# A change to a kernel

A Trainium2 kernel in Tile. Each change is traced through the code before it is run; then its result is given, and at the end why.

## The inputs

From the reference program:

~~~python
D_MODEL = 1024
BATCH = 1
SEQ = 2048
DEPTH = 1
DEC_BATCH = 8
DEC_SEQ = 4
PAST_LEN = 2048
PAGE_SIZE = 128
ATT_HEAD_DIM = 64
ATT_HEADS = (D_MODEL // 2) // ATT_HEAD_DIM
ATT_KV_HEADS = ATT_HEADS // 4
ATT_GROUP = ATT_HEADS // ATT_KV_HEADS
ATT_WIDTH = ATT_HEADS * ATT_HEAD_DIM
WINDOW = 128
NUM_BUCKETS = 32
MAX_DISTANCE = 128
HG_KEY = 128
HG_VAL = 128
HG_HEADS = (D_MODEL // 2) // HG_VAL
HG_WIDTH = HG_HEADS * HG_VAL
HG_FDIM = HG_HEADS * HG_KEY
HG_CHUNK = 64
MIX_WIDTH = ATT_WIDTH + HG_WIDTH
D_FF = ((8 * D_MODEL // 3 + 127) // 128) * 128
CONV_W = 3
RMS_EPS = 1e-6
SPLITS = (ATT_WIDTH, ATT_KV_HEADS * ATT_HEAD_DIM, ATT_KV_HEADS * ATT_HEAD_DIM,
          HG_FDIM, HG_FDIM, HG_WIDTH, HG_WIDTH)
PROJ_WIDTH = sum(SPLITS)
SPLIT_IDX = [sum(SPLITS[:i + 1]) for i in range(len(SPLITS) - 1)]
kernel_name = 'hymba_swa_sink_hgrn2_convffn_step'
_first_inputs = setup_inputs
_narrow_inputs = setup_inputs
~~~

The reference program's inputs, by name, type and shape:

~~~text
x_prompt: float32 [1, 2048, 1024]
x_sample: float32 [8, 4, 1024]
cache_k_win: float32 [1, 8, 128, 2, 64]
cache_v_win: float32 [1, 8, 128, 2, 64]
state_hgrn: float32 [1, 8, 4, 128, 128]
state_conv: float32 [1, 8, 2, 2816]
norm1_g: float32 [1, 1024]
w_in: float32 [1, 1024, 2816]
attn_sinks: float32 [1, 8]
rel_bias: float32 [32, 8]
lb_gamma: float32 [2, 512]
attn_out_g: float32 [1, 512]
hg_out_g: float32 [1, 512]
w_out: float32 [1, 1024, 1024]
norm2_g: float32 [1, 1024]
w_ffn_in: float32 [1, 1024, 5632]
conv_w: float32 [1, 3, 2816]
conv_b: float32 [1, 2816]
w_ffn_out: float32 [1, 2816, 1024]
final_g: float32 [1024]
~~~

## The kernel

This version passes the check below. Parts that the changes do not touch are left out, as marked.

~~~python
from contextlib import ExitStack
import numpy as np
import concourse.bass as bass
import concourse.tile as tile
from concourse import mybir
from concourse._compat import with_exitstack
F32 = mybir.dt.float32
F32R = mybir.dt.float32r
I32 = mybir.dt.int32
AF = mybir.ActivationFunctionType
ALU = mybir.AluOpType
AX = mybir.AxisListType
P = 128
SEQ = 2048
NS = 32
KT = 8
NH = 4
DFF = 2816
NFF = DFF // P
EPS = 1e-6
NEG = -1.0e30
LEVELS = (64, 32, 16, 8, 4, 2)
GROUPS = (2,) * 11
XTRA = 544
TQ = [512, 512, 512, 544]
BLK = [[(0, 512)]] * 3 + [[(0, 272), (272, 272)]]
V_N1, V_N2, V_NF, V_AG, V_HG, V_LB, V_CW, V_CB, V_SK, V_SR = 0, 8, 16, 24, 28, 32, 40, 106, 128, 136
V_N = 137
C_ID, C_SCAN, C_M1 = 0, 128, 672
C_N = 688
@with_exitstack
def hybrid_step(ctx, tc, ins, outs):
# ... lines 33 to 35 left out
    cst = ctx.enter_context(tc.tile_pool(name="cst", bufs=1))
    wp = ctx.enter_context(tc.tile_pool(name="wp", bufs=2))
    xp = ctx.enter_context(tc.tile_pool(name="xp", bufs=1))
    sp = ctx.enter_context(tc.tile_pool(name="sp", bufs=1))
    pg = ctx.enter_context(tc.tile_pool(name="pg", bufs=1, space=bass.MemoryType.PSUM))
    pm = ctx.enter_context(tc.tile_pool(name="pm", bufs=1, space=bass.MemoryType.PSUM))
    dp = ctx.enter_context(tc.tile_pool(name="dp", bufs=1, space=bass.MemoryType.DRAM))
    NX, NA, NB, NL, NG, NM = 49, 8, 6, 4, 3, 5
    def xx(shape, name, dt=F32):
        return xp.tile(shape, dt, tag="xx", name=name, bufs=NX)
    def ta(shape, name, dt=F32):
        return xp.tile(shape, dt, tag="ta", name=name, bufs=NA)
    def tb(shape, name, dt=F32):
        return xp.tile(shape, dt, tag="tb", name=name, bufs=NB)
    def ld(shape, name, dt=F32):
        return xp.tile(shape, dt, tag="ld", name=name, bufs=NL)
    def gbank(shape, name):
        return pg.tile(shape, F32, tag="g", name=name, bufs=NG)
    def mbank(shape, name):
        return pm.tile(shape, F32, tag="m", name=name, bufs=NM)
    def small(shape, name, bufs=4):
        return sp.tile(shape, F32, tag="s_" + name, name=name, bufs=bufs)
    def hilo(src, hi, lo):
        act(hi, src, AF.Copy)
        dve.tensor_tensor(out=lo, in0=src, in1=hi.bitcast(F32), op=ALU.subtract)
    wcount = [0]
    def weight(src, n=1024):
        i = wcount[0]
        wcount[0] += 1
        raw = wp.tile([P, 1024], F32, tag="raw", name=f"wr{i}", bufs=2)
        hi = wp.tile([P, 1024], F32R, tag="hl", name=f"wh{i}", bufs=6)
        lo = wp.tile([P, 1024], F32R, tag="hl", name=f"wl{i}", bufs=6)
        nc.sync.dma_start(raw[:, :n], src)
        hilo(raw[:, :n], hi[:, :n], lo[:, :n])
        return hi, lo
    def gemm(out, terms):
        n = 3 * len(terms)
        i = 0
        for wh, wl, xh, xl in terms:
            for a, b in ((wh, xh), (wh, xl), (wl, xh)):
                nc.tensor.matmul(out, lhsT=a, rhs=b, start=(i == 0), stop=(i == n - 1))
                i += 1
    vec = cst.tile([P, V_N], F32, tag="vec", name="vec")
    nc.sync.dma_start(vec, ins["vec"])
    con = cst.tile([P, C_N], F32, tag="con", name="con")
    nc.sync.dma_start(con, ins["con"])
    ident = con[:, C_ID:C_ID + P]
    reset = con[:, C_SCAN:C_SCAN + XTRA]
    ones = cst.tile([P, P], F32, tag="ones", name="ones")
    nc.gpsimd.memset(ones, 1.0)
    epsc = cst.tile([P, 1], F32, tag="epsc", name="epsc")
    nc.gpsimd.memset(epsc, EPS)
    def pieces(q, w=512):
        return [(0, 512)] + ([(512, NS)] if q == 3 else []) if w == 512 else BLK[q]
    def rms_rstd(acc, q, dim, name, pcs=None):
        r = xx([P, TQ[q]], f"rs_{name}")
        for o, n in (BLK[q] if pcs is None else pcs):
            ps = mbank([P, n], f"ss_{name}")
            nc.tensor.matmul(ps, lhsT=ones, rhs=acc[:, o:o + n], start=True, stop=True)
            act(r[:, o:o + n], ps, AF.Ln, scale=1.0 / dim, bias=epsc)
            act(r[:, o:o + n], r[:, o:o + n], AF.Exp, scale=-0.5)
        return r
    def norm_hilo(q, get, n, goff, dim, name):
        acc = xx([P, TQ[q]], f"acc_{name}")
        act(acc, get(0), AF.Square)
        for k in range(1, n):
            t = tb([P, TQ[q]], f"sq_{name}")
            act(t, get(k), AF.Square)
            dve.tensor_tensor(out=acc, in0=acc, in1=t, op=ALU.add)
        r = rms_rstd(acc, q, dim, name)
        his, los = [], []
        for k in range(n):
            h = ta([P, TQ[q]], f"h_{name}")
            dve.scalar_tensor_tensor(out=h, in0=get(k), scalar=vec[:, goff + k:goff + k + 1], in1=r,
                                     op0=ALU.mult, op1=ALU.mult)
            hi = xx([P, TQ[q]], f"hi_{name}{k}", F32R)
            lo = xx([P, TQ[q]], f"lo_{name}{k}", F32R)
            hilo(h, hi, lo)
            his.append(hi)
            los.append(lo)
        return his, los
    def norm1(q):
        def load(k, alloc=ld):
            t = alloc([P, TQ[q]], f"xr{q}_{k}")
            nc.sync.dma_start(t, ins[f"x{q}"][:, k, :])
            return t
        get = load
        if q == 0:
            raw = [load(k, xx) for k in range(KT)]
            get = raw.__getitem__
        return norm_hilo(q, get, KT, V_N1, 1024, f"n1{q}")
    xn = {0: norm1(0)}
    lmask = cst.tile([P, 64 * 7 + P], I32, tag="lmask", name="lmask")
# ... lines 129 to 135 left out
    scr = dp.tile([8, 384], F32, tag="scr", name="scr")
# ... lines 137 to 141 left out
    bias = []
    for h2 in range(4):
# ... lines 144 to 150 left out
        bt = cst.tile([P, 2, 256], F32, tag=f"bias{h2}", name=f"bias{h2}")
        dve.tensor_copy(bt, bps)
        bias.append(bt)
    def bias_sample():
        bias_s = xx([P, 2, 160], "bias_s")
        sel = [ld([4, 4, P], "sel") for _ in range(2)]
        for z in range(2):
            nc.sync.dma_start(sel[z], ins["sel"][:, 4 * z:4 * z + 4, :])
        sps = mbank([P, 132], "sps")
        for h in range(8):
            nc.tensor.matmul(sps, lhsT=sel[h // 4][:, h % 4, :], rhs=bias[h // 2][0:4, h % 2, 0:132],
                             start=(h == 0), stop=(h == 7))
        for z in range(2):
            act(bias_s[:, z, 0:P], sps[:, 0:P], AF.Copy)
        bnew = xx([P, 4], "bnew")
        dve.tensor_copy(bnew, sps[:, P:132])
        bneg = xx([P, 16], "bneg")
        m1 = con[:, C_M1:C_M1 + 16]
        dve.tensor_scalar(out=bneg, in0=m1, scalar1=-NEG, scalar2=NEG, op0=ALU.mult, op1=ALU.add)
        btmp = xx([P, 16, 4], "btmp")
        dve.tensor_tensor(out=btmp, in0=m1.unsqueeze(2).to_broadcast([P, 16, 4]),
                          in1=bnew.unsqueeze(1).to_broadcast([P, 16, 4]), op=ALU.mult)
        dve.tensor_tensor(out=bias_s[:, :, P:160].rearrange("p z (b t) -> p z b t", t=4),
                          in0=btmp.rearrange("p (z b) t -> p z b t", z=2),
                          in1=bneg.rearrange("p (z b) -> p z b", z=2).unsqueeze(3).to_broadcast([P, 2, 8, 4]), op=ALU.add)
        return bias_s
    lbt = cst.tile([P, 3, NH], F32, tag="lbt", name="lbt")
# ... lines 178 to 192 left out
    ctail = cst.tile([P, NFF, 2], F32, tag="ctail", name="ctail")
    nc.gpsimd.memset(ctail, 0.0)
    cst_s = cst.tile([P, NFF, 8, 2], F32, tag="cst_s", name="cst_s")
    nc.sync.dma_start(cst_s, ins["conv_s"])
    kprev = [None]
    vprev = [None]
    state = [None] * NH
    def attention(q):
        T = TQ[q]
        xh, xl = xn[q]
        kh = xx([P, T], f"kh{q}", F32R)
        kl = xx([P, T], f"kl{q}", F32R)
        vt = xx([P, T], f"vt{q}")
        kraw = xx([P, P + NS], f"kraw{q}") if q == 3 else None
        qsm = xx([P, 4, NS], f"qsm{q}") if q == 3 else None
        qh = [xx([P, T], f"qh{q}{c}", F32R) for c in range(4)]
        ql = [xx([P, T], f"ql{q}{c}", F32R) for c in range(4)]
        for u in range(6):
            wh, wl = weight(ins["w_in"][u])
            wh = wh.rearrange("p (k f) -> p k f", f=P)
            wl = wl.rearrange("p (k f) -> p k f", f=P)
            for o, n in BLK[q]:
                ps = gbank([P, n], "ga")
                gemm(ps, [(wh[:, k, :], wl[:, k, :], xh[k][:, o:o + n], xl[k][:, o:o + n]) for k in range(KT)])
                last = o + n - NS
                if u == 0:
                    hi, lo = kh[:, o:o + n], kl[:, o:o + n]
                    act(hi, ps, AF.Copy)
                    dve.tensor_tensor(out=lo, in0=ps, in1=hi.bitcast(F32), op=ALU.subtract)
                    if q == 3 and o > 0:
                        dve.tensor_copy(kraw, ps[:, n - NS - P:n])
                elif u == 1:
                    act(vt[:, o:o + n], ps, AF.Copy)
                else:
                    c = u - 2
                    hi, lo = qh[c][:, o:o + n], ql[c][:, o:o + n]
                    act(hi, ps, AF.Copy, scale=0.125)
                    dve.scalar_tensor_tensor(out=lo, in0=ps, scalar=0.125, in1=hi.bitcast(F32),
                                             op0=ALU.mult, op1=ALU.subtract)
                    if q == 3 and o > 0:
                        act(qsm[:, c, :], ps[:, n - NS:n], AF.Copy, scale=0.125)
        oat = [xx([P, T], f"oat{q}{c}") for c in range(4)]
        kj = kprev[0]
        if kj is not None:
            for t, s in zip(kj, (kh, kl)):
# ... lines 238 to 240 left out
            nc.tensor.transpose(vtp[:, j, :], vt[:, j * P:(j + 1) * P], ident)
        blocks = []
        for j in range(4):
            v = xx([P, 8, 64], "vpad", F32R)
            dve.memset(v.bitcast(F32), 0.0)
            src = vtp[:, j, :].rearrange("p (a d) -> p a d", a=2)
            act(v[:, 0:4:3, :], src, AF.Copy)
            dve.tensor_tensor(out=v[:, 4:8:3, :], in0=src, in1=v[:, 0:4:3, :].bitcast(F32), op=ALU.subtract)
            blocks.append(v)
        for j in range(4):
# ... lines 251 to 255 left out
                kc = (kh[:, (j - 1) * P:(j + 1) * P], kl[:, (j - 1) * P:(j + 1) * P])
            vb = [vprev[0] if j == 0 else blocks[j - 1], blocks[j]] if has else [blocks[j]]
            qc = slice(j * P, (j + 1) * P)
            ops = mbank([P, 4, P], "ops")
            for kv in range(2):
                r = slice(64 * kv, 64 * kv + 64)
                mx = small([P, 4], "mx")
                pt = []
                for hp in range(2):
                    sps_ = mbank([P, 2, nk], "sps")
                    for c2 in range(2):
                        c = 2 * hp + c2
                        for i, (a, b) in enumerate(((qh, kc[0]), (qh, kc[1]), (ql, kc[0]))):
                            nc.tensor.matmul(sps_[:, c2, :], lhsT=a[c][r, qc], rhs=b[r, :],
                                             start=(i == 0), stop=(i == 2))
                    p_ = ta([P, 2, nk], "pp")
                    h0 = 4 * kv + 2 * hp
# ... lines 273 to 302 left out
                        nc.tensor.matmul(ops.rearrange("p a d -> p (a d)"), lhsT=a, rhs=b.rearrange("p a d -> p (a d)"),
                                         start=(kv == 0 and kb == 0 and i == 0),
                                         stop=(kv == 1 and kb == nk // P - 1 and i == 2))
            for c in range(4):
                act(oat[c][:, qc], ops[:, c, :], AF.Copy)
        if q < 3:
            kprev[0] = tuple(sp.tile([P, 256], F32R, tag="kj", name=f"kj{q}", bufs=4) for _ in range(2))
            for t, s in zip(kprev[0], (kh, kl)):
                dve.tensor_copy(t[:, 0:P], s[:, 384:512].bitcast(F32))
        vprev[0] = blocks[3]
        if q == 3:
            attention_sample(qsm, kraw, vt, oat, bias_sample())
        return norm_hilo(q, oat.__getitem__, 4, V_AG, 512, f"an{q}")
    def attention_sample(qsm, kraw, vt, oat, bias_s):
        nc.sync.dma_start(outs["nkp"], kraw[:, 0:P])
        nc.sync.dma_start(outs["nvp"], vt[:, 384:512])
        nc.sync.dma_start(outs["nks"], kraw[:, P:P + NS])
        nc.sync.dma_start(outs["nvs"], vt[:, 512:544])
        qbd = xx([P, 8, 4, 2, 4], "qbd")
        dve.memset(qbd, 0.0)
        for kv in range(2):
            r = slice(64 * kv, 64 * kv + 64)
            dve.tensor_copy(qbd[r, :, :, kv, :], qsm[r].rearrange("p c (b t) -> p b t c", t=4))
        ck = [None, None]
        cv = [None, None]
        for z in range(2):
# ... lines 329 to 335 left out
        nc.tensor.transpose(vps, vt[:, 512:544], ident)
        vs = xx([NS, P], "vs")
        act(vs, vps, AF.Copy)
        ops = mbank([P, 8, 4, 2, 4], "opss")
        for z in range(2):
            sps_ = mbank([P, 160], "spss")
            for b in range(4):
                lq = qbd[:, 4 * z + b].rearrange("p t v c -> p (t v c)")
                nc.tensor.matmul(sps_[32 * b:32 * b + 32, 0:P], lhsT=lq, rhs=ck[z][:, b, :], start=True, stop=True)
# ... lines 345 to 373 left out
        for kv in range(2):
            r = slice(64 * kv, 64 * kv + 64)
            for c in range(4):
                dve.tensor_copy(oat[c][r, 512:544].rearrange("p (b t) -> p b t", t=4), ops[r, :, :, kv, c])
    def hgrn_values(q):
        xh, xl = xn[q]
        vh = [xx([P, 512], f"vh{q}{j}") for j in range(4)]
        if q == 3:
            vh.append(xx([NS, 512], "vhs"))
        for g in range(2):
            ws = []
            for kh in range(2):
                a, b = weight(ins["w_in"][6 + 2 * g + kh])
                ws.append((a.rearrange("p (k f) -> p k f", f=256), b.rearrange("p (k f) -> p k f", f=256)))
            for j, v in enumerate(vh):
                m = P if j < 4 else NS
                c = slice(j * P, j * P + m)
                ps = gbank([m, 256], "gv")
                gemm(ps, [(xh[k][:, c], xl[k][:, c], ws[k // 4][0][:, k % 4, :], ws[k // 4][1][:, k % 4, :])
                          for k in range(KT)])
                act(v[:, 256 * g:256 * g + 256], ps, AF.Copy)
        return vh
    def proj(q, u, name):
        xh, xl = xn[q]
        wh, wl = weight(ins["w_in"][u])
        wh = wh.rearrange("p (k f) -> p k f", f=P)
        wl = wl.rearrange("p (k f) -> p k f", f=P)
        for o, n in BLK[q]:
            ps = gbank([P, n], name)
            gemm(ps, [(wh[:, k, :], wl[:, k, :], xh[k][:, o:o + n], xl[k][:, o:o + n]) for k in range(KT)])
            yield o, n, ps
    def bview(t, b, w=512):
        return t[:, :w].rearrange("p (n two b) -> p n two b", two=2, b=b)
    def hgrn_head(q, h, vh):
        T = TQ[q]
        lbc, oml, nml = lbt[:, 0, h:h + 1], lbt[:, 1, h:h + 1], lbt[:, 2, h:h + 1]
        sg = xx([P, T], "sg")
        qs = xx([P, T], "qs")
        for o, n, ps in proj(q, 10 + 2 * h, "gf"):
            act(sg[:, o:o + n], ps, AF.Sigmoid)
        for o, n, ps in proj(q, 11 + 2 * h, "gq"):
            act(qs[:, o:o + n], ps, AF.Sigmoid)
            dve.tensor_tensor(out=qs[:, o:o + n], in0=ps, in1=qs[:, o:o + n], op=ALU.mult)
        cb = xx([P, T], "cb")
        act(cb, sg, AF.Ln, scale=oml, bias=lbc)
        dve.tensor_tensor_scan(out=cb, data0=reset[:, :T], data1=cb, initial=0.0, op0=ALU.mult, op1=ALU.add)
        qf = xx([P, T // 2], "qf")
        dve.tensor_scalar(out=qf, in0=sg[:, 1:T:2], scalar1=oml, scalar2=lbc, op0=ALU.mult, op1=ALU.add)
        dve.tensor_tensor(out=qf, in0=qf, in1=qs[:, 1:T:2], op=ALU.mult)
        kk = sg
        dve.tensor_scalar(out=kk, in0=sg, scalar1=nml, scalar2=oml, op0=ALU.mult, op1=ALU.add)
        A = xx([P, 4, P], "amat")
        dve.memset(A, 0.0)
        for li, b in enumerate(LEVELS):
            e = tb([P, 512], "lev")
            ev, cv_, qv, kv_ = bview(e, b), bview(cb, b), bview(qs, b), bview(kk, b)
# ... lines 430 to 432 left out
            act(ev[:, :, 0, :], ev[:, :, 0, :], AF.Exp, scale=-1.0)
            dve.tensor_tensor(out=ev[:, :, 1, :], in0=ev[:, :, 1, :], in1=qv[:, :, 1, :], op=ALU.mult)
            dve.tensor_tensor(out=ev[:, :, 0, :], in0=ev[:, :, 0, :], in1=kv_[:, :, 0, :], op=ALU.mult)
            ps = mbank([P, 4, 64], "lps")
            for c in range(4):
                ec = e[:, c * P:(c + 1) * P]
                nc.tensor.matmul(ps[:, c, :], lhsT=ec, rhs=bview(ec, b, P)[:, :, 1, :], start=True, stop=True)
            m = lmask[:, 64 * li:64 * li + 64].rearrange("p (n b) -> p n b", b=b)
            dve.copy_predicated(out=A.rearrange("p c (n two b) -> p c n two b", two=2, b=b)[:, :, :, 1, :],
                                mask=m.unsqueeze(1).to_broadcast([P, 4, 64 // b, b]),
                                data=ps.rearrange("p c (n b) -> p c n b", b=b))
        ps = mbank([P, 4, 64], "lps1")
        for c in range(4):
            nc.tensor.matmul(ps[:, c, :], lhsT=kk[:, c * P:(c + 1) * P], rhs=qf[:, c * 64:c * 64 + 64], start=True, stop=True)
        dve.copy_predicated(out=A[:, :, 1:P:2], mask=lmask[:, 384:448].unsqueeze(1).to_broadcast([P, 4, 64]), data=ps)
        ps = mbank([P, 4, P], "lps0")
        for c in range(4):
            nc.tensor.matmul(ps[:, c, :], lhsT=kk[:, c * P:(c + 1) * P], rhs=qs[:, c * P:(c + 1) * P], start=True, stop=True)
        dve.copy_predicated(out=A, mask=lmask[:, 448:448 + P].unsqueeze(1).to_broadcast([P, 4, P]), data=ps)
        cb4 = cb[:, :512].rearrange("p (c t) -> p c t", t=P)
        ke = xx([P, T], "ke")
# ... lines 454 to 463 left out
        ebl = small([P, 12], "ebl")
# ... lines 465 to 467 left out
        qe = xx([P, T], "qe")
# ... lines 469 to 476 left out
        hv = slice(h * P, (h + 1) * P)
        for c in range(4):
            nc.tensor.matmul(ups[:, c, :], lhsT=kt[:, c, :], rhs=vh[c][:, hv], start=True, stop=True)
        ops = mbank([P, 4, P], "oph")
        for c in range(4):
            S = state[h]
            nc.tensor.matmul(ops[:, c, :], lhsT=vh[c][:, hv], rhs=A[:, c, :], start=True, stop=S is None)
            Sn = sp.tile([P, P], F32, tag="S", name=f"S{h}", bufs=10)
            if S is None:
                dve.tensor_copy(Sn, ups[:, c, :])
            else:
# ... lines 488 to 492 left out
        pcs = [(0, 512)]
        if q == 3:
            nc.sync.dma_start(outs["nsp"][:, h, :], state[h])
            ops_s = hgrn_sample(h, kk, qs, qf, cb, ke, qe, ebl, vh[4])
            act(osq[:, 512:544], ops_s, AF.Square)
            pcs.append((512, NS))
        r = rms_rstd(osq, q, 128, f"hn{q}{h}", pcs)
        oh = xx([P, T], "oh")
        dve.tensor_tensor(out=oh[:, :512], in0=ops.rearrange("p c t -> p (c t)"), in1=r[:, :512], op=ALU.mult)
        if q == 3:
            dve.tensor_tensor(out=oh[:, 512:544], in0=ops_s, in1=r[:, 512:544], op=ALU.mult)
        return oh
    def hgrn_sample(h, kk, qs, qf, cb, ke, qe, ebl, vs):
        w = slice(512, 544)
        hv = slice(h * P, (h + 1) * P)
        e = xx([P, NS], "levs")
        ev, cv_ = bview(e, 2, NS), bview(cb[:, w], 2, NS)
        dve.tensor_tensor(out=ev, in0=cv_, in1=cv_[:, :, 0:1, 1:2].to_broadcast([P, 8, 2, 2]), op=ALU.subtract)
        act(ev[:, :, 1, :], ev[:, :, 1, :], AF.Exp)
        act(ev[:, :, 0, :], ev[:, :, 0, :], AF.Exp, scale=-1.0)
        dve.tensor_tensor(out=ev[:, :, 1, :], in0=ev[:, :, 1, :], in1=bview(qs[:, w], 2, NS)[:, :, 1, :], op=ALU.mult)
        dve.tensor_tensor(out=ev[:, :, 0, :], in0=ev[:, :, 0, :], in1=bview(kk[:, w], 2, NS)[:, :, 0, :], op=ALU.mult)
        ps = mbank([NS, 64], "lpss")
        nc.tensor.matmul(ps[:, 0:16], lhsT=e, rhs=ev[:, :, 1, :], start=True, stop=True)
        nc.tensor.matmul(ps[:, 16:32], lhsT=kk[:, w], rhs=qf[:, 256:272], start=True, stop=True)
        nc.tensor.matmul(ps[:, 32:64], lhsT=kk[:, w], rhs=qs[:, w], start=True, stop=True)
        A = xx([NS, NS], "amats")
        dve.memset(A, 0.0)
        dve.copy_predicated(out=bview(A, 2, NS)[:, :, 1, :], mask=lmask[0:NS, 320:336].rearrange("p (n b) -> p n b", b=2),
                            data=ps[:, 0:16].rearrange("p (n b) -> p n b", b=2))
        dve.copy_predicated(out=A[:, 1:NS:2], mask=lmask[0:NS, 384:400], data=ps[:, 16:32])
        dve.copy_predicated(out=A, mask=lmask[0:NS, 448:480], data=ps[:, 32:64])
        ktp = mbank([NS, P], "ktps")
        nc.tensor.transpose(ktp, ke[:, w], ident)
        kt = xx([NS, P], "kts")
        act(kt, ktp, AF.Copy)
        s0 = [ld([P, 4, P], "s0") for _ in range(2)]
        ops_s = mbank([P, NS], "ophs")
        nc.tensor.matmul(ops_s, lhsT=vs[:, hv], rhs=A, start=True, stop=False)
        for z in range(2):
            nc.sync.dma_start(s0[z], ins["st"][:, h, 4 * z:4 * z + 4, :])
            for b in range(4):
                bb = 4 * z + b
                nc.tensor.matmul(ops_s[:, 4 * bb:4 * bb + 4], lhsT=s0[z][:, b, :],
                                 rhs=qe[:, 512 + 4 * bb:516 + 4 * bb], start=False, stop=(bb == 7))
        for z in range(2):
            vm = xx([NS, 4, P], "vm")
            dve.tensor_tensor(out=vm, in0=vs[:, hv].unsqueeze(1).to_broadcast([NS, 4, P]),
                              in1=bm[:, 4 * z:4 * z + 4].unsqueeze(2).to_broadcast([NS, 4, P]), op=ALU.mult)
            ups = mbank([P, 4, P], "upss")
            nc.tensor.matmul(ups.rearrange("p b v -> p (b v)"), lhsT=kt, rhs=vm.rearrange("p b v -> p (b v)"),
                             start=True, stop=True)
            for b in range(4):
                dve.scalar_tensor_tensor(out=s0[z][:, b, :], in0=s0[z][:, b, :], scalar=ebl[:, 4 + 4 * z + b:5 + 4 * z + b],
                                         in1=ups[:, b, :], op0=ALU.mult, op1=ALU.add)
            nc.sync.dma_start(outs["nss"][:, h, 4 * z:4 * z + 4, :], s0[z])
        return ops_s
    bm = cst.tile([NS, 8], F32, tag="bm", name="bm")
    nc.sync.dma_start(bm, ins["bm"])
    def gate(q, h, oh):
        T = TQ[q]
        t = ta([P, T], "gt")
        for o, n, ps in proj(q, 18 + h, "gg"):
            act(t[:, o:o + n], ps, AF.Sigmoid)
            dve.scalar_tensor_tensor(out=t[:, o:o + n], in0=ps, scalar=vec[:, V_HG + h:V_HG + h + 1],
                                     in1=t[:, o:o + n], op0=ALU.mult, op1=ALU.mult)
        dve.tensor_tensor(out=t, in0=t, in1=oh, op=ALU.mult)
        hi = xx([P, T], f"mh{q}{h}", F32R)
        lo = xx([P, T], f"ml{q}{h}", F32R)
        hilo(t, hi, lo)
        return hi, lo
    def mixer(q):
        an = attention(q)
        vh = hgrn_values(q)
        oh = [hgrn_head(q, h, vh) for h in range(NH)]
        gt = [gate(q, h, oh[h]) for h in range(NH)]
        return an[0] + [g[0] for g in gt], an[1] + [g[1] for g in gt]
    x1 = {}
    def mixer_out(q, mix):
        t = [xx([P, TQ[q]], f"x1_{q}{u}") for u in range(KT)]
        mh, ml = mix
        for u in range(KT):
            xr = ld([P, TQ[q]], f"xo{q}_{u}")
            nc.sync.dma_start(xr, ins[f"x{q}"][:, u, :])
            wh, wl = weight(ins["w_out"][u])
            wh = wh.rearrange("p (k f) -> p k f", f=P)
            wl = wl.rearrange("p (k f) -> p k f", f=P)
            for o, n in BLK[q]:
                ps = gbank([P, n], "go")
                gemm(ps, [(wh[:, k, :], wl[:, k, :], mh[k][:, o:o + n], ml[k][:, o:o + n]) for k in range(KT)])
                dve.tensor_tensor(out=t[u][:, o:o + n], in0=xr[:, o:o + n], in1=ps, op=ALU.add)
        x1[q] = t
    def norm2(q):
        return norm_hilo(q, x1[q].__getitem__, KT, V_N2, 1024, f"n2{q}")
    def ffn_chunk(qs, x2, j):
        wa = weight(ins["w_fi"][2 * j])
        wg = weight(ins["w_fi"][2 * j + 1])
        wa = [w.rearrange("p (k f) -> p k f", f=P) for w in wa]
        wg = [w.rearrange("p (k f) -> p k f", f=P) for w in wg]
        tap = [vec[:, V_CW + 22 * i + j:V_CW + 22 * i + j + 1] for i in range(3)]
        cb = vec[:, V_CB + j:V_CB + j + 1]
        ys = []
        for q in qs:
            xh, xl = x2[q]
            T = TQ[q]
            W = 562 if q == 3 else 514
            a = tb([P, W], "fa")
            act(a[:, 0:2], ctail[:, j, :], AF.Copy)
            if q == 3:
                asv = a[:, 514:562].rearrange("p (b t) -> p b t", t=6)
                act(asv[:, :, 0:2], cst_s[:, j, :, :], AF.Copy)
            for o, n in BLK[q]:
                ps = gbank([P, n], "fpa")
                gemm(ps, [(wa[0][:, k, :], wa[1][:, k, :], xh[k][:, o:o + n], xl[k][:, o:o + n]) for k in range(KT)])
                m = min(n, 512 - o)
                act(a[:, 2 + o:2 + o + m], ps[:, 0:m], AF.Copy)
                if m < n:
                    act(asv[:, :, 2:6], ps[:, m:n].rearrange("p (b t) -> p b t", t=4), AF.Copy)
            act(ctail[:, j, :], a[:, 512:514], AF.Copy)
            if q == 3:
                act(cst_s[:, j], asv[:, :, 4:6], AF.Copy)
            s = tb([P, W - 2], "fs")
            act(s, a[:, 2:W], AF.Identity, scale=tap[2], bias=cb)
            dve.scalar_tensor_tensor(out=s, in0=a[:, 1:W - 1], scalar=tap[1], in1=s, op0=ALU.mult, op1=ALU.add)
            dve.scalar_tensor_tensor(out=s, in0=a[:, 0:W - 2], scalar=tap[0], in1=s, op0=ALU.mult, op1=ALU.add)
            act(s, s, AF.Silu)
            y = tb([P, T], "fy")
            for o, n in BLK[q]:
                ps = gbank([P, n], "fpg")
                gemm(ps, [(wg[0][:, k, :], wg[1][:, k, :], xh[k][:, o:o + n], xl[k][:, o:o + n]) for k in range(KT)])
                m = min(n, 512 - o)
                dve.tensor_tensor(out=y[:, o:o + m], in0=s[:, o:o + m], in1=ps[:, 0:m], op=ALU.mult)
                if m < n:
                    dve.tensor_tensor(out=y[:, 512:544].rearrange("p (b t) -> p b t", t=4),
                                      in0=s[:, 512:560].rearrange("p (b t) -> p b t", t=6)[:, :, 2:6],
                                      in1=ps[:, m:n].rearrange("p (b t) -> p b t", t=4), op=ALU.mult)
            yt = ta
            hi = yt([P, T], "fyh", F32R)
            lo = yt([P, T], "fyl", F32R)
            hilo(y, hi, lo)
            ys.append((hi, lo))
        return ys
    def ffn_out(qs, gi, ys):
        G = len(ys)
        for v in range(4):
            wh, wl = weight(ins[f"w_fo{gi}"][v], 256 * G)
            wh = wh[:, :256 * G].rearrange("p (j f) -> p j f", f=256)
            wl = wl[:, :256 * G].rearrange("p (j f) -> p j f", f=256)
            for qi, q in enumerate(qs):
                for u2 in range(2):
                    f = slice(u2 * P, u2 * P + P)
                    for o, n in BLK[q]:
                        ps = mbank([P, n], "fpo")
                        gemm(ps, [(wh[:, j, f], wl[:, j, f], ys[j][qi][0][:, o:o + n], ys[j][qi][1][:, o:o + n])
                                  for j in range(G)])
                        t = x1[q][2 * v + u2][:, o:o + n]
                        dve.tensor_tensor(out=t, in0=t, in1=ps, op=ALU.add)
    def final(q):
        x = x1[q]
        T = TQ[q]
        acc = xx([P, T], "facc")
        act(acc, x[0], AF.Square)
        for k in range(1, KT):
            t = tb([P, T], "fsq")
            act(t, x[k], AF.Square)
            dve.tensor_tensor(out=acc, in0=acc, in1=t, op=ALU.add)
        r = rms_rstd(acc, q, 1024, f"fin{q}")
        for k in range(KT):
            dve.scalar_tensor_tensor(out=x[k], in0=x[k], scalar=vec[:, V_NF + k:V_NF + k + 1], in1=r,
                                     op0=ALU.mult, op1=ALU.mult)
            nc.sync.dma_start(outs[f"y{q}"][:, k, :], x[k])
    for half in range(2):
        qa, qb = 2 * half, 2 * half + 1
        mix = mixer(qa)
        xn[qb] = norm1(qb)
        mixer_out(qa, mix)
        mix = mixer(qb)
        x2 = {qa: norm2(qa)}
        mixer_out(qb, mix)
        x2[qb] = norm2(qb)
        qs = (qa, qb)
        j = 0
        for gi, G in enumerate(GROUPS):
            ys = []
            for _ in range(G):
                ys.append(ffn_chunk(qs, x2, j))
                j += 1
            if gi == len(GROUPS) - 1 and half == 0:
                xn[2] = norm1(2)
            ffn_out(qs, gi, ys)
        for q in qs:
            final(q)
    nc.sync.dma_start(outs["ncp"], ctail)
    nc.sync.dma_start(outs["ncs"], cst_s)
def _buckets(n):
    n = np.maximum(n, 0)
    nf = np.maximum(n, 1).astype(np.float32)
    large = 16 + (np.log(nf / np.float32(16)) / np.float32(np.log(8.0)) * np.float32(16)).astype(np.int32)
    return np.where(n < 16, n, np.minimum(large, 31))
# ... lines 692 to 694 left out
    reset = np.ones(XTRA, np.float32)
# ... lines 696 to 720 left out
    return con, lm, onehot.astype(np.float32), msk, sel, bm, np.ascontiguousarray(np.eye(P, dtype=np.float32)[::-1])
def _tile_k(w):
    k = w.shape[0] // P
    return w.reshape(k, P, w.shape[1]).transpose(1, 0, 2).reshape(P, -1)
def _layout(i):
# ... lines 726 to 731 left out
    qa = [np.concatenate([w[:, 64 * c:64 * c + 64], w[:, 256 + 64 * c:320 + 64 * c]], 1) for c in range(4)]
    units = [_tile_k(w[:, 512:640]), _tile_k(w[:, 640:768])] + [_tile_k(t) for t in qa]
    qh, fh, ih, gh = (w[:, 768 + 512 * j:1280 + 512 * j] for j in range(4))
# ... lines 735 to 761 left out
    def col(v):
        return v.reshape(-1, P).T
    cw = i["conv_w"][0]
    lb = i["lb_gamma"]
    a["vec"] = np.ascontiguousarray(np.concatenate(
        [col(i["norm1_g"][0]), col(i["norm2_g"][0]), col(i["final_g"]), agp, col(i["hg_out_g"][0]),
         col(lb[0]), col(lb[1]), col(cw[0]), col(cw[1]), col(cw[2]), col(i["conv_b"][0]),
         np.broadcast_to(sink[None, :], (P, 8)), np.tile(sink, 16)[:, None]], 1))
# ... lines 770 to 778 left out
OUTS = {
# ... lines 780 to 786 left out
    def kv(t):
        return t.T.reshape(1, 1, P, 2, 64)
    def kvs(c, n):
        return np.concatenate([c, n.T.reshape(8, 4, P)], 1).reshape(1, 8, P, 2, 64)
# ... lines 791 to 798 left out
def kernel(**inputs):
# ... lines 800 to 803 left out
    ins = {n: nc.dram_tensor("in_" + n, a.shape, mybir.dt.from_np(a.dtype), kind="ExternalInput").ap()
           for n, a in arrays.items()}
    outs = {n: nc.dram_tensor("out_" + n, s, F32, kind="ExternalOutput").ap() for n, s in OUTS.items()}
# ... lines 807 to 811 left out
    return tuple(np.ascontiguousarray(t, dtype=np.float32) for t in res)
~~~

## The check

Each version is built for the chip and then run in the instruction-level simulator with its race detector on. The run must end, and the outputs must be finite and agree with the reference within bounds. A version can fail by a data race, a semaphore race, a deadlock, NaN or inf, wrong values, a read of memory that it has not written, or a refusal by the build. The simulator fills memory that was never written with NaN and refuses most reads of bytes that still belong to an earlier tile. Tile gives a tile its slot at its first write; tiles of one tag take their slots in the order in which the code first writes them, while other ready work may be reordered; a deadlock over slots is found when the kernel is built. The race detector takes semaphore waits and drains, with what follows from them, as order. Queue order serves between TensorE's matmuls and transposes, except in the row-tile case below; on another engine it does not order a compute instruction's write after an earlier compute instruction's read, whatever the distance. It also counts as data races, when nothing orders them, two engines on one PSUM bank and 32-partition quadrant, reads included; two matmuls from different row tiles of one tiling mode into one bank and quadrant; and two Pool instructions in which different Q7 cores both read or both write the same 16 partitions, the cores being counted from each operand's start partition. A wait on an engine's compute instruction covers its earlier compute instructions. Most reads of SBUF or PSUM bytes last written under another tensor's name are refused, padding included.

## Change 1, to the kernel above

~~~diff
--- before.py
+++ after.py
@@ -40,7 +40,7 @@
     pg = ctx.enter_context(tc.tile_pool(name="pg", bufs=1, space=bass.MemoryType.PSUM))
     pm = ctx.enter_context(tc.tile_pool(name="pm", bufs=1, space=bass.MemoryType.PSUM))
     dp = ctx.enter_context(tc.tile_pool(name="dp", bufs=1, space=bass.MemoryType.DRAM))
-    NX, NA, NB, NL, NG, NM = 49, 8, 6, 4, 3, 5
+    NX, NA, NB, NL = 48, 8, 6, 4
     def xx(shape, name, dt=F32):
         return xp.tile(shape, dt, tag="xx", name=name, bufs=NX)
     def ta(shape, name, dt=F32):
@@ -50,9 +50,13 @@
     def ld(shape, name, dt=F32):
         return xp.tile(shape, dt, tag="ld", name=name, bufs=NL)
     def gbank(shape, name):
-        return pg.tile(shape, F32, tag="g", name=name, bufs=NG)
+        return pg.tile(shape, F32, tag="g", name=name, bufs=2)
+    def sbank(shape, name):
+        return pm.tile(shape, F32, tag="s", name=name, bufs=2)
+    def obank(shape, name):
+        return pm.tile(shape, F32, tag="o", name=name, bufs=2)
     def mbank(shape, name):
-        return pm.tile(shape, F32, tag="m", name=name, bufs=NM)
+        return pm.tile(shape, F32, tag="m", name=name, bufs=2)
     def small(shape, name, bufs=4):
         return sp.tile(shape, F32, tag="s_" + name, name=name, bufs=bufs)
     def hilo(src, hi, lo):
@@ -88,7 +92,7 @@
     def pieces(q, w=512):
         return [(0, 512)] + ([(512, NS)] if q == 3 else []) if w == 512 else BLK[q]
     def rms_rstd(acc, q, dim, name, pcs=None):
-        r = xx([P, TQ[q]], f"rs_{name}")
+        r = (tb if pcs is None else xx)([P, TQ[q]], f"rs_{name}")
         for o, n in (BLK[q] if pcs is None else pcs):
             ps = mbank([P, n], f"ss_{name}")
             nc.tensor.matmul(ps, lhsT=ones, rhs=acc[:, o:o + n], start=True, stop=True)
@@ -96,7 +100,7 @@
             act(r[:, o:o + n], r[:, o:o + n], AF.Exp, scale=-0.5)
         return r
     def norm_hilo(q, get, n, goff, dim, name):
-        acc = xx([P, TQ[q]], f"acc_{name}")
+        acc = tb([P, TQ[q]], f"acc_{name}")
         act(acc, get(0), AF.Square)
         for k in range(1, n):
             t = tb([P, TQ[q]], f"sq_{name}")
@@ -195,6 +199,9 @@
     cst_s = cst.tile([P, NFF, 8, 2], F32, tag="cst_s", name="cst_s")
     nc.sync.dma_start(cst_s, ins["conv_s"])
     kprev = [None]
+    gate_ins = [None]
+    fi = [0]
+    silu_ins = [None]
     vprev = [None]
     state = [None] * NH
     def attention(q):
@@ -204,9 +211,7 @@
         kl = xx([P, T], f"kl{q}", F32R)
         vt = xx([P, T], f"vt{q}")
         kraw = xx([P, P + NS], f"kraw{q}") if q == 3 else None
-        qsm = xx([P, 4, NS], f"qsm{q}") if q == 3 else None
-        qh = [xx([P, T], f"qh{q}{c}", F32R) for c in range(4)]
-        ql = [xx([P, T], f"ql{q}{c}", F32R) for c in range(4)]
+        qo = xp.tile([P, 4, T], F32, tag="qo", name=f"qo{q}", bufs=1)
         for u in range(6):
             wh, wl = weight(ins["w_in"][u])
             wh = wh.rearrange("p (k f) -> p k f", f=P)
@@ -217,21 +222,15 @@
                 last = o + n - NS
                 if u == 0:
                     hi, lo = kh[:, o:o + n], kl[:, o:o + n]
-                    act(hi, ps, AF.Copy)
-                    dve.tensor_tensor(out=lo, in0=ps, in1=hi.bitcast(F32), op=ALU.subtract)
+                    kact = act(hi, ps, AF.Copy)
+                    kins = dve.tensor_tensor(out=lo, in0=ps, in1=hi.bitcast(F32), op=ALU.subtract)
                     if q == 3 and o > 0:
                         dve.tensor_copy(kraw, ps[:, n - NS - P:n])
                 elif u == 1:
                     act(vt[:, o:o + n], ps, AF.Copy)
                 else:
                     c = u - 2
-                    hi, lo = qh[c][:, o:o + n], ql[c][:, o:o + n]
-                    act(hi, ps, AF.Copy, scale=0.125)
-                    dve.scalar_tensor_tensor(out=lo, in0=ps, scalar=0.125, in1=hi.bitcast(F32),
-                                             op0=ALU.mult, op1=ALU.subtract)
-                    if q == 3 and o > 0:
-                        act(qsm[:, c, :], ps[:, n - NS:n], AF.Copy, scale=0.125)
-        oat = [xx([P, T], f"oat{q}{c}") for c in range(4)]
+                    act(qo[:, c, o:o + n], ps, AF.Copy, scale=0.125)
         kj = kprev[0]
         if kj is not None:
             for t, s in zip(kj, (kh, kl)):
@@ -242,7 +241,8 @@
         blocks = []
         for j in range(4):
             v = xx([P, 8, 64], "vpad", F32R)
-            dve.memset(v.bitcast(F32), 0.0)
+            with tc.issue_after(kins.ins):
+                dve.memset(v.bitcast(F32), 0.0)
             src = vtp[:, j, :].rearrange("p (a d) -> p a d", a=2)
             act(v[:, 0:4:3, :], src, AF.Copy)
             dve.tensor_tensor(out=v[:, 4:8:3, :], in0=src, in1=v[:, 0:4:3, :].bitcast(F32), op=ALU.subtract)
@@ -256,17 +256,20 @@
                 kc = (kh[:, (j - 1) * P:(j + 1) * P], kl[:, (j - 1) * P:(j + 1) * P])
             vb = [vprev[0] if j == 0 else blocks[j - 1], blocks[j]] if has else [blocks[j]]
             qc = slice(j * P, (j + 1) * P)
-            ops = mbank([P, 4, P], "ops")
+            qh = tb([P, 4, P], "qh", F32R)
+            ql = tb([P, 4, P], "ql", F32R)
+            hilo(qo[:, :, qc], qh, ql)
+            ops = obank([P, 4, P], "ops")
             for kv in range(2):
                 r = slice(64 * kv, 64 * kv + 64)
                 mx = small([P, 4], "mx")
                 pt = []
                 for hp in range(2):
-                    sps_ = mbank([P, 2, nk], "sps")
+                    sps_ = sbank([P, 2, nk], "sps")
                     for c2 in range(2):
                         c = 2 * hp + c2
                         for i, (a, b) in enumerate(((qh, kc[0]), (qh, kc[1]), (ql, kc[0]))):
-                            nc.tensor.matmul(sps_[:, c2, :], lhsT=a[c][r, qc], rhs=b[r, :],
+                            nc.tensor.matmul(sps_[:, c2, :], lhsT=a[r, c, :], rhs=b[r, :],
                                              start=(i == 0), stop=(i == 2))
                     p_ = ta([P, 2, nk], "pp")
                     h0 = 4 * kv + 2 * hp
@@ -303,26 +306,28 @@
                         nc.tensor.matmul(ops.rearrange("p a d -> p (a d)"), lhsT=a, rhs=b.rearrange("p a d -> p (a d)"),
                                          start=(kv == 0 and kb == 0 and i == 0),
                                          stop=(kv == 1 and kb == nk // P - 1 and i == 2))
-            for c in range(4):
-                act(oat[c][:, qc], ops[:, c, :], AF.Copy)
+            act(qo[:, :, qc], ops, AF.Copy)
         if q < 3:
-            kprev[0] = tuple(sp.tile([P, 256], F32R, tag="kj", name=f"kj{q}", bufs=4) for _ in range(2))
+            kprev[0] = tuple(sp.tile([P, 256], F32R, tag="kj", name=f"kj{q}", bufs=2) for _ in range(2))
             for t, s in zip(kprev[0], (kh, kl)):
                 dve.tensor_copy(t[:, 0:P], s[:, 384:512].bitcast(F32))
         vprev[0] = blocks[3]
         if q == 3:
-            attention_sample(qsm, kraw, vt, oat, bias_sample())
-        return norm_hilo(q, oat.__getitem__, 4, V_AG, 512, f"an{q}")
-    def attention_sample(qsm, kraw, vt, oat, bias_s):
+            with tc.issue_after(kins.ins), tc.issue_after(kact.ins):
+                bias_s = bias_sample()
+            attention_sample(qo, kraw, vt, bias_s, kins)
+        return norm_hilo(q, lambda c: qo[:, c, :], 4, V_AG, 512, f"an{q}")
+    def attention_sample(qo, kraw, vt, bias_s, kins):
         nc.sync.dma_start(outs["nkp"], kraw[:, 0:P])
         nc.sync.dma_start(outs["nvp"], vt[:, 384:512])
         nc.sync.dma_start(outs["nks"], kraw[:, P:P + NS])
         nc.sync.dma_start(outs["nvs"], vt[:, 512:544])
         qbd = xx([P, 8, 4, 2, 4], "qbd")
-        dve.memset(qbd, 0.0)
+        with tc.issue_after(kins.ins):
+            dve.memset(qbd, 0.0)
         for kv in range(2):
             r = slice(64 * kv, 64 * kv + 64)
-            dve.tensor_copy(qbd[r, :, :, kv, :], qsm[r].rearrange("p c (b t) -> p b t c", t=4))
+            dve.tensor_copy(qbd[r, :, :, kv, :], qo[r, :, 512:544].rearrange("p c (b t) -> p b t c", t=4))
         ck = [None, None]
         cv = [None, None]
         for z in range(2):
@@ -336,9 +341,9 @@
         nc.tensor.transpose(vps, vt[:, 512:544], ident)
         vs = xx([NS, P], "vs")
         act(vs, vps, AF.Copy)
-        ops = mbank([P, 8, 4, 2, 4], "opss")
+        ops = obank([P, 8, 4, 2, 4], "opss")
         for z in range(2):
-            sps_ = mbank([P, 160], "spss")
+            sps_ = sbank([P, 160], "spss")
             for b in range(4):
                 lq = qbd[:, 4 * z + b].rearrange("p t v c -> p (t v c)")
                 nc.tensor.matmul(sps_[32 * b:32 * b + 32, 0:P], lhsT=lq, rhs=ck[z][:, b, :], start=True, stop=True)
@@ -374,7 +379,7 @@
         for kv in range(2):
             r = slice(64 * kv, 64 * kv + 64)
             for c in range(4):
-                dve.tensor_copy(oat[c][r, 512:544].rearrange("p (b t) -> p b t", t=4), ops[r, :, :, kv, c])
+                dve.tensor_copy(qo[r, c, 512:544].rearrange("p (b t) -> p b t", t=4), ops[r, :, :, kv, c])
     def hgrn_values(q):
         xh, xl = xn[q]
         vh = [xx([P, 512], f"vh{q}{j}") for j in range(4)]
@@ -410,20 +415,21 @@
         sg = xx([P, T], "sg")
         qs = xx([P, T], "qs")
         for o, n, ps in proj(q, 10 + 2 * h, "gf"):
-            act(sg[:, o:o + n], ps, AF.Sigmoid)
+            gate_ins[0] = act(sg[:, o:o + n], ps, AF.Sigmoid)
         for o, n, ps in proj(q, 11 + 2 * h, "gq"):
             act(qs[:, o:o + n], ps, AF.Sigmoid)
             dve.tensor_tensor(out=qs[:, o:o + n], in0=ps, in1=qs[:, o:o + n], op=ALU.mult)
         cb = xx([P, T], "cb")
         act(cb, sg, AF.Ln, scale=oml, bias=lbc)
-        dve.tensor_tensor_scan(out=cb, data0=reset[:, :T], data1=cb, initial=0.0, op0=ALU.mult, op1=ALU.add)
+        scan = dve.tensor_tensor_scan(out=cb, data0=reset[:, :T], data1=cb, initial=0.0, op0=ALU.mult, op1=ALU.add)
         qf = xx([P, T // 2], "qf")
         dve.tensor_scalar(out=qf, in0=sg[:, 1:T:2], scalar1=oml, scalar2=lbc, op0=ALU.mult, op1=ALU.add)
         dve.tensor_tensor(out=qf, in0=qf, in1=qs[:, 1:T:2], op=ALU.mult)
         kk = sg
         dve.tensor_scalar(out=kk, in0=sg, scalar1=nml, scalar2=oml, op0=ALU.mult, op1=ALU.add)
         A = xx([P, 4, P], "amat")
-        dve.memset(A, 0.0)
+        with tc.issue_after(scan.ins):
+            dve.memset(A, 0.0)
         for li, b in enumerate(LEVELS):
             e = tb([P, 512], "lev")
             ev, cv_, qv, kv_ = bview(e, b), bview(cb, b), bview(qs, b), bview(kk, b)
@@ -433,7 +439,7 @@
             act(ev[:, :, 0, :], ev[:, :, 0, :], AF.Exp, scale=-1.0)
             dve.tensor_tensor(out=ev[:, :, 1, :], in0=ev[:, :, 1, :], in1=qv[:, :, 1, :], op=ALU.mult)
             dve.tensor_tensor(out=ev[:, :, 0, :], in0=ev[:, :, 0, :], in1=kv_[:, :, 0, :], op=ALU.mult)
-            ps = mbank([P, 4, 64], "lps")
+            ps = sbank([P, 4, 64], "lps")
             for c in range(4):
                 ec = e[:, c * P:(c + 1) * P]
                 nc.tensor.matmul(ps[:, c, :], lhsT=ec, rhs=bview(ec, b, P)[:, :, 1, :], start=True, stop=True)
@@ -441,11 +447,11 @@
             dve.copy_predicated(out=A.rearrange("p c (n two b) -> p c n two b", two=2, b=b)[:, :, :, 1, :],
                                 mask=m.unsqueeze(1).to_broadcast([P, 4, 64 // b, b]),
                                 data=ps.rearrange("p c (n b) -> p c n b", b=b))
-        ps = mbank([P, 4, 64], "lps1")
+        ps = sbank([P, 4, 64], "lps1")
         for c in range(4):
             nc.tensor.matmul(ps[:, c, :], lhsT=kk[:, c * P:(c + 1) * P], rhs=qf[:, c * 64:c * 64 + 64], start=True, stop=True)
         dve.copy_predicated(out=A[:, :, 1:P:2], mask=lmask[:, 384:448].unsqueeze(1).to_broadcast([P, 4, 64]), data=ps)
-        ps = mbank([P, 4, P], "lps0")
+        ps = sbank([P, 4, P], "lps0")
         for c in range(4):
             nc.tensor.matmul(ps[:, c, :], lhsT=kk[:, c * P:(c + 1) * P], rhs=qs[:, c * P:(c + 1) * P], start=True, stop=True)
         dve.copy_predicated(out=A, mask=lmask[:, 448:448 + P].unsqueeze(1).to_broadcast([P, 4, P]), data=ps)
@@ -477,11 +483,11 @@
         hv = slice(h * P, (h + 1) * P)
         for c in range(4):
             nc.tensor.matmul(ups[:, c, :], lhsT=kt[:, c, :], rhs=vh[c][:, hv], start=True, stop=True)
-        ops = mbank([P, 4, P], "oph")
+        ops = obank([P, 4, P], "oph")
         for c in range(4):
             S = state[h]
             nc.tensor.matmul(ops[:, c, :], lhsT=vh[c][:, hv], rhs=A[:, c, :], start=True, stop=S is None)
-            Sn = sp.tile([P, P], F32, tag="S", name=f"S{h}", bufs=10)
+            Sn = sp.tile([P, P], F32, tag="S", name=f"S{h}", bufs=8)
             if S is None:
                 dve.tensor_copy(Sn, ups[:, c, :])
             else:
@@ -493,7 +499,7 @@
         pcs = [(0, 512)]
         if q == 3:
             nc.sync.dma_start(outs["nsp"][:, h, :], state[h])
-            ops_s = hgrn_sample(h, kk, qs, qf, cb, ke, qe, ebl, vh[4])
+            ops_s = hgrn_sample(h, kk, qs, qf, cb, ke, qe, ebl, vh[4], scan)
             act(osq[:, 512:544], ops_s, AF.Square)
             pcs.append((512, NS))
         r = rms_rstd(osq, q, 128, f"hn{q}{h}", pcs)
@@ -502,7 +508,7 @@
         if q == 3:
             dve.tensor_tensor(out=oh[:, 512:544], in0=ops_s, in1=r[:, 512:544], op=ALU.mult)
         return oh
-    def hgrn_sample(h, kk, qs, qf, cb, ke, qe, ebl, vs):
+    def hgrn_sample(h, kk, qs, qf, cb, ke, qe, ebl, vs, scan):
         w = slice(512, 544)
         hv = slice(h * P, (h + 1) * P)
         e = xx([P, NS], "levs")
@@ -517,7 +523,8 @@
         nc.tensor.matmul(ps[:, 16:32], lhsT=kk[:, w], rhs=qf[:, 256:272], start=True, stop=True)
         nc.tensor.matmul(ps[:, 32:64], lhsT=kk[:, w], rhs=qs[:, w], start=True, stop=True)
         A = xx([NS, NS], "amats")
-        dve.memset(A, 0.0)
+        with tc.issue_after(scan.ins):
+            dve.memset(A, 0.0)
         dve.copy_predicated(out=bview(A, 2, NS)[:, :, 1, :], mask=lmask[0:NS, 320:336].rearrange("p (n b) -> p n b", b=2),
                             data=ps[:, 0:16].rearrange("p (n b) -> p n b", b=2))
         dve.copy_predicated(out=A[:, 1:NS:2], mask=lmask[0:NS, 384:400], data=ps[:, 16:32])
@@ -527,7 +534,7 @@
         kt = xx([NS, P], "kts")
         act(kt, ktp, AF.Copy)
         s0 = [ld([P, 4, P], "s0") for _ in range(2)]
-        ops_s = mbank([P, NS], "ophs")
+        ops_s = obank([P, NS], "ophs")
         nc.tensor.matmul(ops_s, lhsT=vs[:, hv], rhs=A, start=True, stop=False)
         for z in range(2):
             nc.sync.dma_start(s0[z], ins["st"][:, h, 4 * z:4 * z + 4, :])
@@ -595,12 +602,13 @@
         for q in qs:
             xh, xl = x2[q]
             T = TQ[q]
-            W = 562 if q == 3 else 514
-            a = tb([P, W], "fa")
+            a = tb([P, 514], "fa")
             act(a[:, 0:2], ctail[:, j, :], AF.Copy)
+            parts = [(a[:, 0:512], a[:, 1:513], a[:, 2:514])]
             if q == 3:
-                asv = a[:, 514:562].rearrange("p (b t) -> p b t", t=6)
+                asv = small([P, 8, 6], "fas", 2)
                 act(asv[:, :, 0:2], cst_s[:, j, :, :], AF.Copy)
+                parts.append((asv[:, :, 0:4], asv[:, :, 1:5], asv[:, :, 2:6]))
             for o, n in BLK[q]:
                 ps = gbank([P, n], "fpa")
                 gemm(ps, [(wa[0][:, k, :], wa[1][:, k, :], xh[k][:, o:o + n], xl[k][:, o:o + n]) for k in range(KT)])
@@ -611,21 +619,18 @@
             act(ctail[:, j, :], a[:, 512:514], AF.Copy)
             if q == 3:
                 act(cst_s[:, j], asv[:, :, 4:6], AF.Copy)
-            s = tb([P, W - 2], "fs")
-            act(s, a[:, 2:W], AF.Identity, scale=tap[2], bias=cb)
-            dve.scalar_tensor_tensor(out=s, in0=a[:, 1:W - 1], scalar=tap[1], in1=s, op0=ALU.mult, op1=ALU.add)
-            dve.scalar_tensor_tensor(out=s, in0=a[:, 0:W - 2], scalar=tap[0], in1=s, op0=ALU.mult, op1=ALU.add)
-            act(s, s, AF.Silu)
+            s = tb([P, T], "fs")
+            outs_ = [s[:, 0:512], s[:, 512:T].rearrange("p (b t) -> p b t", t=4)]
+            for (a0, a1, a2), so in zip(parts, outs_):
+                act(so, a2, AF.Identity, scale=tap[2], bias=cb)
+                dve.scalar_tensor_tensor(out=so, in0=a1, scalar=tap[1], in1=so, op0=ALU.mult, op1=ALU.add)
+                dve.scalar_tensor_tensor(out=so, in0=a0, scalar=tap[0], in1=so, op0=ALU.mult, op1=ALU.add)
+            silu_ins[0] = act(s, s, AF.Silu)
             y = tb([P, T], "fy")
             for o, n in BLK[q]:
                 ps = gbank([P, n], "fpg")
                 gemm(ps, [(wg[0][:, k, :], wg[1][:, k, :], xh[k][:, o:o + n], xl[k][:, o:o + n]) for k in range(KT)])
-                m = min(n, 512 - o)
-                dve.tensor_tensor(out=y[:, o:o + m], in0=s[:, o:o + m], in1=ps[:, 0:m], op=ALU.mult)
-                if m < n:
-                    dve.tensor_tensor(out=y[:, 512:544].rearrange("p (b t) -> p b t", t=4),
-                                      in0=s[:, 512:560].rearrange("p (b t) -> p b t", t=6)[:, :, 2:6],
-                                      in1=ps[:, m:n].rearrange("p (b t) -> p b t", t=4), op=ALU.mult)
+                dve.tensor_tensor(out=y[:, o:o + n], in0=s[:, o:o + n], in1=ps, op=ALU.mult)
             yt = ta
             hi = yt([P, T], "fyh", F32R)
             lo = yt([P, T], "fyl", F32R)
@@ -642,7 +647,8 @@
                 for u2 in range(2):
                     f = slice(u2 * P, u2 * P + P)
                     for o, n in BLK[q]:
-                        ps = mbank([P, n], "fpo")
+                        fi[0] += 1
+                        ps = (sbank, obank, mbank)[fi[0] % 3]([P, n], "fpo")
                         gemm(ps, [(wh[:, j, f], wl[:, j, f], ys[j][qi][0][:, o:o + n], ys[j][qi][1][:, o:o + n])
                                   for j in range(G)])
                         t = x1[q][2 * v + u2][:, o:o + n]
@@ -650,7 +656,7 @@
     def final(q):
         x = x1[q]
         T = TQ[q]
-        acc = xx([P, T], "facc")
+        acc = tb([P, T], "facc")
         act(acc, x[0], AF.Square)
         for k in range(1, KT):
             t = tb([P, T], "fsq")
@@ -664,10 +670,12 @@
     for half in range(2):
         qa, qb = 2 * half, 2 * half + 1
         mix = mixer(qa)
-        xn[qb] = norm1(qb)
+        with tc.issue_after(gate_ins[0].ins):
+            xn[qb] = norm1(qb)
         mixer_out(qa, mix)
         mix = mixer(qb)
-        x2 = {qa: norm2(qa)}
+        with tc.issue_after(gate_ins[0].ins):
+            x2 = {qa: norm2(qa)}
         mixer_out(qb, mix)
         x2[qb] = norm2(qb)
         qs = (qa, qb)
@@ -678,7 +686,8 @@
                 ys.append(ffn_chunk(qs, x2, j))
                 j += 1
             if gi == len(GROUPS) - 1 and half == 0:
-                xn[2] = norm1(2)
+                with tc.issue_after(silu_ins[0].ins):
+                    xn[2] = norm1(2)
             ffn_out(qs, gi, ys)
         for q in qs:
             final(q)
~~~

### Trace

1. The diff, hunk by hunk.
   - Pools: tag `xx` goes from 49 to 48 slots. PSUM tags become `g`, `s`, `o`, `m`, two banks each.
   - `rms_rstd` without `pcs`, and `acc` in `norm_hilo` and `final`, move from `xx` to `tb` (6 slots).
   - New handles: `gate_ins`, `silu_ins`, `fi`, `kins`, `kact`, `scan`.
   - Attention: `qh`, `ql`, `qsm`, `oat` become one tile `qo` [P,4,T]; per-block `qh`/`ql` are in `tb`. The score bank is in `s`, the output bank in `o`.
   - `issue_after` goes around memsets, `bias_sample`, `norm1`, `norm2`.
   - `kj` drops from 4 to 2 slots, `S` from 10 to 8.
   - HGRN: `lps*` to `s`, `oph` and `ophs` to `o`.
   - FFN: `fa` is 514 wide, the sample part goes to `fas`, `fs` is T wide, and `fpo` rotates over three tags.

2. PSUM count. 2+2+2+2 = 8 banks of 2 KiB. The largest shapes, such as [P,4,P] = 512 columns, fit a bank. The total is exactly the eight that exist, and two live tiles never share one.

3. SBUF growth. `xx` is 48·2176 = 104448 against 49·2176 = 106624, and `qo` adds 4·544·4 = 8704. `kj` gives back 2·1024, `S` 2·512, and `tb` 6·(2272−2176) = 576, while `fas` adds 2·192 = 384. Net growth is −2176+8704−2048−1024−576+384 = 3264 bytes. The visible tags sum to about 207680 bytes of about 212,800. Left-out lines keep the total from being formed, so no refusal can be claimed here.

4. `qo`: who writes first? `act(qo[:, c, o:o + n], ps, AF.Copy, scale=0.125)` covers all c for u=2..5 and all of T. Block j then reads `qo[:, :, qc]` through `hilo`, and `act(qo[:, :, qc], ops, AF.Copy)` overwrites that slice. Could that destroy queries still needed? The scores use `qh`/`ql`, which are copies, and later blocks use other columns. Sample columns 512:544 are read into `qbd` before the final `dve.tensor_copy(qo[r, c, 512:544]...)`. The slices are tracked dependencies, so the overwrite is ordered.

5. `tb`, 6 slots. In a norm: `acc`, rotating `sq`, then `r`, with at most about three needed at once. In attention: `qh` and `ql` per block, released after the scores. In the FFN: `fa`, `fs`, `fy` per q, each consumed within the chunk. Nothing holds a `tb` tile across a phase, so six suffice.

6. `kj` with 2 slots. The pair from q is last read in attention of q+1, and the new pair is first written after that attention's blocks. Its releases depend on nothing later. `S` with 8 holds old and new state for four heads, which is enough.

7. `issue_after` edges. Each names an instruction traced earlier on ACT or DVE, so edges run forward in program order. `gate_ins[0]` is set in `hgrn_head` before the first use, and `silu_ins[0]` in `ffn_chunk` before `norm1(2)`. No backward edge appears. The alias `act` is defined in unseen lines; whether it returns the instruction is not shown.

8. FFN. For q<3, `s[:, 512:T].rearrange(...)` names an empty slice that `zip` then drops. What the builder does on an empty view is not shown. For q=3, columns 0:512 come from `a` and 512:544 from `asv` (4 of 6 per sequence); `asv[:,:,0:2]` and `2:6` are both written first. The arithmetic is unchanged.

9. `xx` occupancy within a head, q=3, head 3: x1[2] 8, xn 16, an 16/2 = 8, `vh` 5, older `oh` 3 = 40. Visible temporaries `sg`, `qs`, `cb`, `qf`, `A`, `ke`, `qe` bring 47, leaving one. Unseen lines decide `kt` and any other; with `kt` in `xx`, this reaches 48.

10. `xx` occupancy at the end of half 0. Which tiles are alive when `x2[qb] = norm2(1)` writes its outputs?
    - `x1[0]` and `x1[1]`: 8 each, read until `final`, so 16.
    - `x2[0]`: `hi`/`lo`, 16, read by every `ffn_chunk` up to j=21.
    - `x2[1]`: another 16, equally long-lived.
    - `vprev[0] = blocks[3]` from attention(1): one `vpad` tile from `xx`. It is read by `vb = [vprev[0] if j == 0 else ...] if has` in attention(2), in half 1.
    The sum is 16+16+16+1 = 49 against `NX` = 48.

11. Does the passing version confirm the count? There `r` also sat in `xx`. Before `hi_7` it held 16+16+1+1+14 = 48; `r` ends with the read for h_7, and `hi_7`, `lo_7` then bring 49, exactly its `NX`. Moving `acc` and `r` to `tb` frees nothing at that final point, because both are already dead there. The reduction to 48 therefore removes the slot that `vprev` occupies.

12. Could one of the 49 go earlier? `has` is computed in unseen lines, but `kprev` is carried from q=1 into q=2 beside `vprev`, and attention over the previous 128 keys needs their values, so the read in attention(2) stands. `mix` for q=1 is already free by then: in `mixer_out(1)`, at u=6, 16+16+8+7+1 = 48, and `x1[1][7]` is first written after the last gemm that reads `mix`. So `mixer_out` passes and `norm2(1)` is met next.

13. Follow the last tile. `lo_n21` 7 finds no slot. A release of `x2` needs the last `ffn_chunk`, whose gemm on q=1 reads `xl[7]`, the very tile waiting. A release of `x1` needs `final`, after `ffn_out`. A release of `vprev` needs attention(2), which needs `xn[2]`, whose `xx` tiles are first written after this one in the tag. Every release waits on the blocked write. Half 1 would not show this: after q=3 `vprev` has no reader, so 48 suffices there.

14. Weighing. PSUM, ordering and values show no fault. The empty view and the unseen space total stay undecided. The slot shortage is certain on every schedule, since the 49 tiles must coexist. The forecast is a deadlock over `xx` slots, found while the kernel is built, at the second `norm2` of half 0.

Verdict before the run: it deadlocks (chance of passing: 6 in 100).

### Result

The version deadlocked.

~~~text
DeadlockException: Deadlock detected!
Tile fas_16673 (needed by I-16674, InstActivation from kernel.py::610) is waiting for a slot of tag 's_fas' of pool 'sp' (bufs=2); all of that tag's slots are held by fas_16055, fas_16256.
Tile wh63_5181 (needed by I-5184, InstActivation from kernel.py::63) is waiting for a slot of tag 'hl' of pool 'wp' (bufs=6); all of that tag's slots are held by wh60_5033, wh61_5039, wh62_5175, wl60_5034, wl61_5040, wl62_5176.
Tile xr2_4_9696 (needed by I-9697, InstDMACopy from kernel.py::124) is waiting for a slot of tag 'ld' of pool 'xp' (bufs=4); all of that tag's slots are held by xr2_0_9677, xr2_1_9681, xr2_2_9686, xr2_3_9691.
Tile wr65_5354 (needed by I-5357, InstDMACopy from kernel.py::72) is waiting for a slot of tag 'raw' of pool 'wp' (bufs=2); all of that tag's slots are held by wr63_5180, wr64_5316.
Tile lo_n217_5029 (needed by I-5031, InstTensorTensor from kernel.py::64) is waiting for a slot of tag 'xx' of pool 'xp' (bufs=48); all of that tag's slots are held by hi_n200_4630, hi_n201_4636, hi_n202_4642, hi_n203_4648, hi_n204_4654, hi_n205_4660, hi_n206_4666, hi_n207_4672, hi_n210_4986, hi_n211_4992, hi_n212_4998, hi_n213_5004, hi_n214_5010, hi_n215_5016, hi_n216_5022, hi_n217_5028, lo_n200_4631, lo_n201_4637, lo_n202_4643, lo_n203_4649, lo_n204_4655, lo_n205_4661, lo_n206_4667, lo_n207_4673, lo_n210_4987, lo_n211_4993, lo_n212_4999, lo_n213_5005, lo_n214_5011, lo_n215_5017, lo_n216_5023 [cut]
Tile fpa_5188 (needed by I-5189, InstMatmult from kernel.py::80) is waiting for a slot of tag 'g' of pool 'pg' (bufs=2); all of that tag's slots are held by fpa_5111, fpg_5144.
If the tiles on a line above must be live at the same time, raise bufs= for their tag or give some of them another tag.
  line 816, in kernel: with tile.TileContext(nc) as tc:
~~~

## Trying a fix

Steps 10 and 13 found this fault. The `xx` line, `bufs=48`, has `lo_n217_5029` waiting; its holder list is cut after 31 `x2` tiles. The other waits follow from it. A repair must take `vprev` out of `xx`; `ld` can hold its 2048 bytes without more space.

~~~diff
--- before.py
+++ after.py
@@ -241,5 +241,5 @@
         blocks = []
         for j in range(4):
-            v = xx([P, 8, 64], "vpad", F32R)
+            v = (ld if j == 3 and q < 3 else xx)([P, 8, 64], "vpad", F32R)
             with tc.issue_after(kins.ins):
                 dve.memset(v.bitcast(F32), 0.0)
~~~

With the carried block in `ld`, `xx` needs exactly 16+16+16 = 48 at `norm2(1)`, and SBUF does not grow. `ld` keeps three slots between attentions and two while old and new blocks overlap; printed loads need at most two together. Unseen cache loads in attention(3) likely use `ld` too, but the old block is released before them. The risk is a later fault in half 1 that the deadlock hid, such as a race or an `xx` peak. Chance of passing: 77 in 100.

The patched version passed the check.

The run confirms that taking the carried block out of `xx` clears the deadlock, that 48 slots then suffice in both halves, and that the build accepts the space; the patched version was not run on a chip. It is a cure. It gives up one `ld` slot between attentions, so fewer loads can wait ahead. The try's sentence that a repair must take `vprev` out of `xx` is too strict: by the count, `NX` = 49 would clear this shortage too. It would take 2176 bytes more; that version was not run, and the left-out lines leave open whether the space holds. That cache loads use `ld` was guessed from left-out lines.

## Why change 1 failed

The rule is from the code and the message: a tile keeps its slot until its last access, so tiles that must coexist need as many slots, whatever the order. A block carried from one attention to the next counts throughout the feed-forward phase between them. The earlier kernel was protected by its one further slot; its `acc` and `r` were already dead at the fullest point, so moving them to `tb` saved nothing there.

On a chip. The build stops while the instructions are being ordered, so no program exists and nothing reaches a chip.

The trace in hindsight. Step 1's `lps*` to `s` is too wide, since `lpss` stays in `mbank`; nothing turns on it. Steps 10 and 13 decided it, and the count in step 11 holds.

Steps 3, 7, 8 and 9 left doubts resting on left-out lines or the builder. The message reaches ordering with q=3 `fas` tiles, so the empty view and the `act` handle did not stop tracing. The patched version adds no SBUF and fits, so the space doubt closes; with 48 `xx` slots it also clears the head of step 9. Step 12's reading of `has` was inferred from unseen lines, and the run fits it.

To carry over. When a slot count is lowered because some tiles moved to another tag, recount the live tiles where the tag is fullest and check that the moved tiles were alive there; include any tile carried over to a later iteration, such as `vprev`.
